# A change to a kernel

A Trainium2 kernel in raw Bass for eight cores. Each change is traced through the code before it is run; then its result is given, and at the end why.

## The inputs

From the reference program:

~~~python
D_MODEL = 1024
BATCH = 2
SEQ = 16384
DEPTH = 2
DEC_BATCH = 8
DEC_SEQ = 16
PAST_LEN = 1024
CHUNK = 64
WINDOW = 128
N_WIN_CHUNKS = WINDOW // CHUNK
HEAD_DIM = 64
N_Q_HEADS = 8
N_KV_HEADS = 2
GROUP = N_Q_HEADS // N_KV_HEADS
ATTN_WIDTH = N_Q_HEADS * HEAD_DIM
KV_WIDTH = N_KV_HEADS * HEAD_DIM
POOL_WINDOWS = (2, 4, 8, 16)
N_POOL_GROUPS = 4
POOL_WIDTH = 512
POOL_GROUP_DIM = POOL_WIDTH // N_POOL_GROUPS
POOL_MAXW = max(POOL_WINDOWS)
POOL_HIST = POOL_MAXW - 1
N_BRANCHES = 2
IN_WIDTH = ATTN_WIDTH + 2 * KV_WIDTH + POOL_WIDTH + N_BRANCHES * D_MODEL
D_FF = 2816
CONV_WIDTH = 3
CONV_HIST = CONV_WIDTH - 1
EPS = 1e-6
NEG_INF = -1e30
kernel_name = "hybrid_streaming_swa_pool_convffn_step"
def setup_inputs(seed: int = 0) -> dict:
    key = jax.random.key(seed)
    ks = jax.random.split(key, 24)
    def nrm(k, shape, scale):
        return jax.random.normal(k, shape, jnp.float32) * scale
    return {
        'x_prompt': nrm(ks[0], (BATCH, SEQ, D_MODEL), 1.0),
        'x_sample': nrm(ks[1], (DEC_BATCH, DEC_SEQ, D_MODEL), 1.0),
        'cache_k': nrm(ks[2], (DEPTH, DEC_BATCH, WINDOW, N_KV_HEADS, HEAD_DIM), 1.0),
        'cache_v': nrm(ks[3], (DEPTH, DEC_BATCH, WINDOW, N_KV_HEADS, HEAD_DIM), 1.0),
        'state_pool': nrm(ks[4], (DEPTH, DEC_BATCH, POOL_HIST, POOL_WIDTH), 1.0),
        'state_conv': nrm(ks[5], (DEPTH, DEC_BATCH, CONV_HIST, 2 * D_FF), 1.0),
        'norm_mix': 1.0 + nrm(ks[6], (DEPTH, D_MODEL), 0.05),
        'w_in': nrm(ks[7], (DEPTH, D_MODEL, IN_WIDTH), D_MODEL ** -0.5),
        'q_norm': 1.0 + nrm(ks[8], (DEPTH, HEAD_DIM), 0.05),
        'k_norm': 1.0 + nrm(ks[9], (DEPTH, HEAD_DIM), 0.05),
        'sinks': nrm(ks[10], (DEPTH, N_Q_HEADS), 1.0),
        'w_pool': nrm(ks[11], (DEPTH, N_POOL_GROUPS, POOL_GROUP_DIM, POOL_GROUP_DIM), POOL_GROUP_DIM ** -0.5),
        'pool_scale': 1.0 + nrm(ks[12], (DEPTH, POOL_WIDTH), 0.05),
        'w_br_attn': nrm(ks[13], (DEPTH, ATTN_WIDTH, D_MODEL), ATTN_WIDTH ** -0.5),
        'w_br_pool': nrm(ks[14], (DEPTH, POOL_WIDTH, D_MODEL), POOL_WIDTH ** -0.5),
        'gate_bias': nrm(ks[15], (DEPTH, N_BRANCHES, D_MODEL), 0.01),
        'w_out': nrm(ks[16], (DEPTH, D_MODEL, D_MODEL), D_MODEL ** -0.5),
        'norm_ffn': 1.0 + nrm(ks[17], (DEPTH, D_MODEL), 0.05),
        'w_up': nrm(ks[18], (DEPTH, D_MODEL, 2 * D_FF), D_MODEL ** -0.5),
        'conv_w': nrm(ks[19], (DEPTH, CONV_WIDTH, 2 * D_FF), CONV_WIDTH ** -0.5),
        'conv_b': nrm(ks[20], (DEPTH, 2 * D_FF), 0.01),
        'w_down': nrm(ks[21], (DEPTH, D_FF, D_MODEL), D_FF ** -0.5),
    }
~~~

## The kernel

This version passes the check below. Parts that the changes do not touch are left out, as marked.

~~~python
from contextlib import ExitStack
import numpy as np
import concourse.bass as bass
import concourse.mybir as mybir
from concourse.bass_utils import run_bass_kernel_spmd
F32 = mybir.dt.float32
BF16 = mybir.dt.bfloat16
ACTF = mybir.ActivationFunctionType
ALU = mybir.AluOpType
NCORES = 8
D = 1024
KT = 8
OWN = 4096
HALO = 384
TS = 16
TP = HALO + OWN
TT = TP + TS
EPS = 1e-6
DFF = 2816
NCH = 44
NJ = 22
PVL = 222
NXS = 4
NFG = 9
FW = 480
N0 = HALO + TS
NE = 194 + TS
MIX_UNITS = [("kv", 2048), ("q", 4096), ("pin", 4096), ("eg0", 4096), ("eg1", 4096), ("eg2", 4096), ("eg3", 4096),
             ("bra", 4096), ("brp", 4096), ("out0", 4096), ("out1", 4096)]
FFN_UNITS = [(f"up{f}", 4096) for f in range(11)] + [(f"dn{u}", 4096 if u < 5 else 2048) for u in range(6)]
UNITS = MIX_UNITS + FFN_UNITS
SIZE = dict(UNITS)
NU = len(UNITS)
UIDX = {n: i for i, (n, _) in enumerate(UNITS)}
OFF_G = [0, 8]
OFF_GB = 16
OFF_PS = 32
OFF_CW = [36, 80, 124]
OFF_CB = 168
OFF_GQ = 212
OFF_GK = 213
OFF_SK = 214
class Banks:
    def __init__(self, n=8):
        self.n = n
        self.clock = 0
        self.rel = {b: b - n for b in range(n)}
        self.busy = set()
        self.old = {}
    def get(self):
        b = min((b for b in range(self.n) if b not in self.busy), key=lambda x: self.rel[x])
        self.busy.add(b)
        return b
    def pair(self):
        c = [b for b in range(0, self.n, 2) if b not in self.busy and b + 1 not in self.busy]
        if not c:
            c = [b for b in range(self.n - 1) if b not in self.busy and b + 1 not in self.busy]
        b = min(c, key=lambda x: max(self.rel[x], self.rel[x + 1]))
        self.busy |= {b, b + 1}
        return b
    def put(self, *bs):
        for b in bs:
            self.clock += 1
            self.busy.discard(b)
            self.rel[b] = self.clock
# ... lines 66 to 122 left out
class Slots:
    def __init__(self):
        self.n = 0
        self.ends = {}
    def take(self, ended_by, slot=None):
        if slot is None:
            slot = self.n % NXS
            self.n += 1
        prev = self.ends.get(slot)
        self.ends[slot] = (f"xs{slot}", ended_by) if ended_by[0] == "st" else ("dve_xn", ended_by)
        return slot, prev
def order_of_work(mg, fg, nm):
    sl = Slots()
    out = []
    add = out.append
    ncast = [0]
    def cast():
        if ncast[0] < len(CASTS):
            add(("cast", ncast[0]))
            ncast[0] += 1
    def load(J, p, slot=None):
        J.slot[p], prev = sl.take((J.k, 2 * p + 1), slot)
        add(("load", J, p, prev))
    def rload(g, p, slot=None):
        g.slot[p], prev = sl.take(("st", g.k, p), slot)
        add(("rload", g, p, prev))
    def loads(J):
        for p in range(4):
            load(J, p)
    def scales(J):
        add(("root", J))
        for p in range(4):
            add(("scale", J, p))
    def projections(G, pooled=True):
        vs = [("v", G, t) for t in list(range(len(G.tiles))) + (["s"] if G.samp else [])]
        def p(j):
            return [("pin", G, j), ("win", G, j)] if pooled else []
        def d(j):
            return [("dT", G, j)] if pooled else []
        def q(c):
            return [("qk", G, c), ("sq", G, c)]
        return [q("k") + ([] if pooled else vs), p(3) + q(0) + [("rms", G, "k")], p(2) + q(1) + [("rms", G, 0)], p(1) + q(2) + [("rms", G, 1)] + d(3),
                q(3) + [("rms", G, 2)] + p(0), (vs[:2] if pooled else []) + [("rms", G, 3)] + (vs[2:] if pooled else []), d(2) + d(1) + d(0)
                + ([("pins", G)] if G.samp else []) + [("state", G)]]
    def att(G):
        n = len(G.att)
        steps = [[] for _ in range(2 * n + 1)]
        for a in range(n):
            steps[2 * a].append(("S", G, a))
            steps[2 * a + 1].append(("PV", G, a))
            steps[2 * a + 2].insert(0, ("T", G, a))
        return steps
    def att_close(*Gs):
        A = [(G, a) for G in Gs for a in range(len(G.att))]
        steps = []
        for i in range(len(A) + 2):
            steps.append(([("T",) + A[i - 2]] if 0 <= i - 2 < len(A) else []) + ([("PV",) + A[i - 1]] if 0 <= i - 1 < len(A) else [])
                         + ([("S",) + A[i]] if i < len(A) else []))
        return steps
    def att_wide(*Gs):
        A = [(G, a) for G in Gs for a in range(len(G.att))]
        steps = [[] for _ in range(2 * len(A) + 2)]
        for i, t in enumerate(A):
            steps[2 * i].append(("S",) + t)
            steps[2 * i + 2].insert(0, ("PV",) + t)
            steps[2 * i + 3].append(("T",) + t)
        return steps
    def mixer(l, i, steps):
        G, last = mg[l][i], i == 8
        job = nm[l, "f", 0] if last else nm[l, "m", i + 2] if l <= i <= 6 else None
        steps = list(steps)
        if last:
            for n in ("up0", "up1", "up2"):
                add(("wload", l, n))
        if job is not None:
            loads(job)
        for m in range(KT):
            add(("E", G, m))
            if steps:
                out.extend(steps.pop(0))
            if m in (1, 3, 5) and 1 <= i <= 7:
                cast()
            if job is not None:
                if 1 <= m <= 4:
                    add(("stat", job, m - 1))
                if m == 5:
                    add(("fold2", job))
                if m == 6:
                    add(("fold3", job))
            if last and m in (1, 3, 5):
                add(("wload", l, f"up{(m + 5) // 2}"))
                add(("wload", l, f"up{(m + 11) // 2}"))
        if last:
            add(("wload", l, "up9"))
            add(("wload", l, "up10"))
        if job is not None:
            scales(job)
        for p in range(4):
            rload(G, p)
        add(("F", G, 0, 0))
        while steps:
            out.extend(steps.pop(0))
        add(("F", G, 0, 1))
        for c in range(4):
            add(("Fx", G, c))
        add(("F", G, 1, 0))
        for c in range(4, 8):
            add(("Fx", G, c))
    def ffn_up(l, g, mid):
        for j in range(NJ):
            add(("up", g, j, 0))
            add(("up", g, j, 1))
            if j > 0:
                add(("gelu", g, j - 1))
            mid(j)
        add(("gelu", g, NJ - 1))
        if g.last or g.samp:
            add(("cstate", g))
    def ffn_down(l, g, job):
        add(("dn", g, 0, 0, 16))
        if job is not None:
            scales(job)
        for c in range(1, 4):
            add(("dn", g, c, 0, 16))
        for c in range(4):
            add(("dn", g, c, 16, NJ))
        for p in range(4):
            rload(g, p)
        for c in range(4):
            add(("dnx", g, c))
        for c in range(4, 8):
            add(("dn", g, c, 0, NJ))
        for c in range(4, 8):
            add(("dnx", g, c))
    def head():
        G0, G1, G2 = mg[0][0:3]
        n0, n1, n2 = (nm[0, "m", i] for i in range(3))
        for p in range(4):
            add(("x2k", n0, p))
        scales(n0)
        add(("xe", G0))
        for p in range(4):
            add(("x2k", n1, p))
        out.extend([("qk", G0, "k"), ("root", n1), ("sq", G0, "k"), ("scale", n1, 0)])
        out.extend([("v", G0, t) for t in (0, 1, 2, "s")])
        out.extend([("scale", n1, 1), ("scale", n1, 2), ("rms", G0, "k")])
        for c in range(4):
            out.extend([("qk", G0, c), ("sq", G0, c)] + ([("rms", G0, c - 1)] if c else []))
        out.extend([("scale", n1, 3), ("qk", G1, "k"), ("sq", G1, "k"), ("rms", G0, 3), ("v", G1, 0), ("v", G1, 1), ("rms", G1, "k"),
                    ("v", G1, 2), ("v", G1, 3), ("wpt", 0)])
        steps = att_wide(G0)
        def piece(*stages):
            out.extend(stages)
            if steps:
                out.extend(steps.pop(0))
        piece(("qk", G1, 0), ("sq", G1, 0))
        piece(("pin", G0, 3), ("win", G0, 3), ("pin", G0, 2), ("win", G0, 2))
        add(("rms", G1, 0))
        piece(("qk", G1, 1), ("sq", G1, 1))
        add(("dT", G0, 3))
        piece(("pin", G0, 1), ("win", G0, 1), ("pin", G0, 0), ("win", G0, 0))
        out.extend([("rms", G1, 1), ("dT", G0, 2)])
        piece(("qk", G1, 2), ("sq", G1, 2))
        add(("dT", G0, 1))
        piece(("pin", G1, 3), ("win", G1, 3))
        out.extend([("rms", G1, 2), ("dT", G0, 0)])
        piece(("qk", G1, 3), ("sq", G1, 3))
        piece(("pin", G1, 2), ("win", G1, 2))
        out.extend([("rms", G1, 3), ("pins", G0), ("state", G0), ("dT", G1, 3)])
        steps = att_wide(G1)
        piece(("pin", G1, 1), ("win", G1, 1))
        add(("pin", G1, 0))
        for f in range(4):
            add(("fold", 0, f))
        add(("win", G1, 0))
        steps = steps[1:]
        for j in (2, 1, 0):
            steps[6 - 2 * j] = steps[6 - 2 * j] + [("dT", G1, j)]
        return steps
    def change():
        g = fg[0][8]
        G0, G1, G2 = mg[1][0:3]
        n0, n1, n2 = (nm[1, "m", i] for i in range(3))
        def mid(j):
            if j == 0:
                loads(n1)
            if 1 <= j <= 4:
                add(("stat", n1, j - 1))
            if j == 6:
                add(("fold2", n1))
            if j == 7:
                add(("fold3", n1))
            if j == 8:
                scales(n1)
            if j == 10:
                loads(n0)
            if j in (11, 13, 15, 17):
                add(("stat", n0, (j - 11) // 2))
            if j == 18:
                add(("fold2", n0))
            if j == 19:
                add(("fold3", n0))
            if j in (3, 5, 7):
                add(("wload", 1, {3: "kv", 5: "q", 7: "pin"}[j]))
            if j == 13:
                add(("exp", 1))
        ffn_up(0, g, mid)
        add(("tables", 1))
        scales(n0)
        load(n2, 0, 4)
        load(n2, 1, 5)
        for p in projections(G1, False):
            out.extend(p)
        for c in range(4):
            add(("dn", g, c, 0, NJ))
        rload(g, 0, 0)
        rload(g, 1, 1)
        load(n2, 2, 2)
        load(n2, 3, 3)
        for c in range(4):
            add(("dnx", g, c))
        add(("xe", G0))
        for p in projections(G0):
            out.extend(p)
        for p in range(4):
            if p < 3:
                add(("pin", G1, 3 - p))
            add(("stat", n2, p))
        add(("wpt", 1))
        steps = att_close(G0, G1)
        for c in range(4, 8):
            add(("dn", g, c, 0, 11))
            out.extend(steps.pop(0))
            if c == 4:
                add(("fold2", n2))
            if c == 5:
                rload(g, 2, 0)
                rload(g, 3, 1)
            if c == 6:
                add(("fold3", n2))
                out.extend([("win", G1, 3), ("win", G1, 2), ("win", G1, 1)])
            add(("dn", g, c, 11, NJ))
        for c in range(4, 8):
            add(("dnx", g, c))
        scales(n2)
        for n in ("eg0", "brp", "bra", "eg1", "out0", "eg2", "eg3", "out1"):
            add(("wload", 1, n))
        add(("dT", G1, 3))
        *parts, rest = projections(G2)
        for p in parts:
            if p[0][0:2] == ("pin", G2):
                if p[0][2] == 3:
                    out.extend([("dT", G1, 2), ("pin", G1, 0), ("win", G1, 0)])
                if p[0][2] == 2:
                    add(("dT", G1, 1))
                if p[0][2] == 1:
                    add(("dT", G1, 0))
            out.extend(p)
            if steps:
                out.extend(steps.pop(0))
        while steps:
            out.extend(steps.pop(0))
        for f in range(4):
            add(("fold", 1, f))
        out.extend(rest)
    for l in range(2):
        begun = head() if l == 0 else []
        for i in range(9):
            steps = begun if i == 0 else att(mg[l][i + 1]) if i < 8 else []
            mixer(l, i, steps)
            if l <= i <= 6:
                for p in projections(mg[l][i + 2]):
                    out.extend(p)
        add(("corr", l))
        for g in fg[l]:
            if l == 0 and g.last:
                change()
                continue
            job = None if g.last else nm[l, "f", g.i + 1]
            def mid(j):
                if g.i == 0 and j % 2 == 0 and j >= 10:
                    add(("wload", l, f"dn{j // 2 - 5}"))
                if l == 0 and g.i > 0 and j in (2, 6, 10):
                    cast()
                if job is not None:
                    if j == 9:
                        loads(job)
                    if j in (11, 13, 15, 17):
                        add(("stat", job, (j - 11) // 2))
                    if j == 18:
                        add(("fold2", job))
                    if j == 20:
                        add(("fold3", job))
            ffn_up(l, g, mid)
            ffn_down(l, g, job)
    return out
CASTS = [(0, n) for n, _ in FFN_UNITS] + [(1, n) for n, _ in UNITS]
BASE = 16512
END = 229344
def build(marks, final):
    nc = bass.Bass("TRN2", target_bir_lowering=False)
    def din(name, shape, dt=F32):
        return nc.dram_tensor(name, list(shape), dt, kind="ExternalInput").ap()
    def dout(name, shape, dt=F32):
        return nc.dram_tensor(name, list(shape), dt, kind="ExternalOutput").ap()
    xT = din("xT", [KT, 128, TT])
    x0p = din("x0p", [4, 128, 2, N0])
    wun = din("wun", [2 * NU, 128, 4096])
    wpt_d = din("wpt", [2, 128, 512])
    pvec = din("pvec", [128, 2 * PVL])
    expA_d = din("expA", [128, 8, 128])
    expB_d = din("expB", [128, 8, 128])
    invc_d = din("invc", [128, 4, 16])
    ident_d = din("ident", [128, 128])
    hv_d = din("hv", [128, 1])
    ckT_d = din("ckT", [2, 128, 128])
    cktm_d = din("cktm", [2, 128, 128])
    cv_d = din("cv", [2, 128, 2, 64])
    sph_d = din("sph", [2, 128, 4, 16])
    scT_d = din("scT", [2, 128, NCH, 2])
    yT_o = dout("yT", [KT, 128, OWN + TS])
    kTo_o = dout("kTo", [2, 128, 128])
    vo_o = dout("vo", [2, 128, 128])
    po_o = dout("po", [2, 128, 4, 16])
    co_o = dout("co", [2, 128, NCH, 2])
    kTs_o = dout("kTs", [2, 128, TS])
    kcp_o = dout("kcp", [2, 128 - TS, 128])
    vs_o = dout("vs", [2, 128, 128])
    ps_o = dout("pso", [2, 128, 4, 16])
    cs_o = dout("cso", [2, 128, NCH, 2])
    xm = [nc.dram_tensor(f"xm{l}", [KT, 128, TT], F32, kind="Internal").ap() for l in range(2)]
    x1 = nc.dram_tensor("x1", [KT, 128, TT], F32, kind="Internal").ap()
    wb = nc.dram_tensor("wb", [2 * NU, 128, 4096], BF16, kind="Internal").ap()
    with ExitStack() as es:
        off = {}
        def tile(name, shape, dt, at_):
            n = (int(np.prod(shape[1:])) * (4 if dt == F32 else 2) + 31) // 32 * 32
            off[name] = (at_, at_ + n)
            assert at_ + n <= END, name
            return nc.alloc_sbuf_tensor_at(name, list(shape), dt, offset=at_)
        top = [BASE]
        def sb(name, shape, dt):
            t = tile(name, shape, dt, top[0])
            top[0] = off[name][1]
            return t
        pv = sb("pv", [128, 2 * PVL], F32)
        hgb = sb("hgb", [128, 32], F32)
        esink = sb("esink", [128, 16], F32)
        epst = sb("epst", [128, 1], F32)
# ... lines 472 to 488 left out
        def mixw(n):
            wt[n] = sb("w_" + n, [128, SIZE[n]], BF16)
        mixw("kv")
        mixw("q")
        mixw("pin")
        xn1 = sb("xn1", [128, KT, 512], BF16)
        dT1 = sb("dT1", [128, 4, 512], BF16)
        aT1 = sb("aT1", [128, 4, 512], BF16)
        expAB = [sb(f"exp{i}", [128, 8, 128], F32) for i in range(2)]
        PT = [sb(f"PT{i}", [128, 2, 1024], BF16) for i in range(2)]
        pinb = [sb(f"pinb{i}", [128, 528], F32) for i in range(3)]
        win = [sb(f"win{i}", [128, 528], F32) for i in range(2)]
        atok = [sb(f"atok{i}", [128, 512], BF16) for i in range(2)]
        kT = [sb(f"kT{i}", [128, 512], BF16) for i in range(2)]
# ... lines 503 to 535 left out
        M = off["mixT"][0]
# ... lines 537 to 556 left out
        psb = es.enter_context(nc.psum_tensor("psb", [128, 8, 512], F32))
        def pvc(l, o, n=1):
            return pv[:, l * PVL + o: l * PVL + o + n]
        def wv(n, k):
            return wt[n][:, 0:SIZE[n]].rearrange("p (k c) -> p k c", k=k)
        mg = [mixer_groups(l) for l in range(2)]
        fg = [ffn_groups(l) for l in range(2)]
        xn, aT, dT = [xn0, xn1], [aT0, aT1], [dT0, dT1]
        for l in range(2):
            for g in mg[l]:
# ... lines 567 to 570 left out
                g.off = g.qo = 0
                g.eA, g.eD, g.eM, g.q = aT[b], dT[b], mixT, qT
                if g.i == 0:
                    g.off = g.qo = g.C0
# ... lines 575 to 580 left out
                g.att = []
                for t, c in enumerate(g.tiles):
                    q0 = max(g.C0 - c, 0)
                    if q0 >= 128 or (g.i == 0 and t == 0):
# ... lines 585 to 596 left out
        for l in range(2):
            for g in mg[l]:
                J = nm[l, "m", g.i] = Norm()
# ... lines 600 to 602 left out
            for g in fg[l]:
                J = nm[l, "f", g.i] = Norm()
# ... lines 605 to 612 left out
        AG = order_of_work(mg, fg, nm)
        dram = {"xT": xT, "x1": x1, "xm0": xm[0], "xm1": xm[1]}
        def stored_by(src, t, n):
            if src == "xT":
                return []
            gs, segs = (mg[int(src[2])], "rsegs") if src[1] == "m" else (fg[0], "osegs")
            return [g for g in gs for (a, b, u) in (g.rsegs if segs == "rsegs" else g.osegs) if u < t + n and t < u + b - a]
        def rows(x, p, t, n):
            return x[2 * p:2 * p + 2, :, t:t + n].rearrange("k p t -> p k t")
        sems, value, bank = {}, {}, {}
        def sem(name):
            if name not in sems:
                sems[name] = es.enter_context(nc.semaphore(name))
            return sems[name]
        def up(name, key, n=1):
            value[name] = value.get(name, 0) + n
            marks[name, key] = value[name]
            return sem(name), n
        def at(name, key):
            assert not final or (name, key) in marks, (name, key)
            return sem(name), marks.get((name, key), 0)
        sq_turn = {it[1:]: i for i, it in enumerate([it for it in AG if it[0] == "sq"])}
        sq_at = list(sq_turn)
        pin_turn = {it[1:]: i for i, it in enumerate([it for it in AG if it[0] == "pin"])}
        pin_at = list(pin_turn)
        pb_at = [x for x in pin_at if x[0] is not mg[0][0]]
        pb_turn = {x: i for i, x in enumerate(pb_at)}
        def pin_tile(G, j):
            return pq0[:, j, :] if G is mg[0][0] else pinb[pb_turn[G, j] % 3]
        att_turn = {it[1:]: i for i, it in enumerate([it for it in AG if it[0] == "S"])}
        mix_turn = {it[1:]: i for i, it in enumerate([it for it in AG if it[0] == "E"])}
        mix_at = list(mix_turn)
        G0_, GL = mg[0][0], mg[0][8]
        def span_of(G, c):
            return 0 if c == "k" else G.C0
        def flat(G):
            return G.i < 2 + G.l
        PB = Banks()
        def pe(e):
            def take(key, *ended):
                b = PB.get()
                bank[key] = b
                old = PB.old.get(b)
                PB.old[b] = ended
                return b, old
            def sum_squares(J, kk):
                e.wait_ge(*at("dve_x2" if J.keep == 0 and kk % 2 else "act_x2", (J.k, kk)))
                e.matmul(out=psb[:, bank["n", J.k], J.A:J.B], lhsT=onesf[:, :], rhs=sqx[kk % 3][:, J.A:J.B],
                         start=kk == 0, stop=kk == 7).then_inc(*up("pe_x2", (J.k, kk)))
            e.wait_ge(*at("dve_const", 0))
            for it in AG:
# ... lines 664 to 682 left out
                elif k == "qk":
# ... lines 684 to 696 left out
                    X, O = (G.X, 0) if c == "k" else (G.eX, G.off)
# ... lines 698 to 705 left out
                    if c == "k" and G is G0_:
                        sum_squares(mg[0][1].J, KT - 1)
                elif k == "rms":
                    c = it[2]
                    a, s = span_of(G, c), sq_turn[G, c] % 2
                    b, old = take(("rms", G.k, c), "act_ln", (G.k, c))
                    if old:
                        e.wait_ge(*at(*old))
# ... lines 714 to 718 left out
                elif k == "v":
# ... lines 720 to 729 left out
                    PB.put(b)
                elif k == "pin":
                    j = it[2]
                    a = 0 if G.own else G.C0 - 16
                    w = wv("pin", 8)
                    name = "dve_dT" if not flat(G) else "act_pinS" if G.samp else "act_pin"
                    b, old = take(("pin", G.k, j), name, (G.k, j))
                    if old:
                        e.wait_ge(*at(*old))
# ... lines 739 to 747 left out
                    if flat(G):
                        PB.put(b)
                elif k == "dT":
                    if not flat(G):
                        PB.put(bank["pin", G.k, it[2]])
                elif k == "S":
                    a = it[2]
# ... lines 755 to 757 left out
                    if nkc == TS:
                        e.wait_ge(*at("kcache", G.l))
                    for X, (kx, nk) in enumerate(((kp, 128), (kc, nkc))):
                        b = PB.pair()
                        bank["s", G.k, a, X] = b
# ... lines 763 to 922 left out
        def act(e):
# ... lines 924 to 930 left out
            for it in AG:
# ... lines 932 to 977 left out
                elif k == "sq":
# ... lines 979 to 988 left out
                    e.activation(out=sq[n % 2][:, a:G.N], in_=psb[:, bank["qk", G.k, c], a:G.N],
                                 func=ACTF.Square).then_inc(*up("act_sq", (G.k, c)))
                elif k == "rms":
                    c = it[2]
                    a, n = span_of(G, c), sq_turn[G, c]
# ... lines 994 to 996 left out
                    r = srt[n % 2][:, a:G.N]
                    e.activation(out=r, in_=psb[:, bank["rms", G.k, c], a:G.N], func=ACTF.Ln, bias=epst[:, 0:1],
                                 scale=1.0).then_inc(*up("act_ln", (G.k, c)))
                    e.wait_ge(*at("act_ln", (G.k, c)))
                    e.activation(out=r, in_=r, func=ACTF.Exp, scale=-0.5).then_inc(*up("act_rt", (G.k, c)))
                elif k == "pin":
                    j = it[2]
                    pb, b = pin_tile(G, j), bank["pin", G.k, j]
                    if pb_turn.get((G, j), 0) >= 3:
                        P, pj = pb_at[pb_turn[G, j] - 3]
                        e.wait_ge(*at("dve_dT", (P.k, pj)))
                        e.wait_ge(*at("pool_ph", (P.k, pj)))
                    e.wait_ge(*at("pe_pin", (G.k, j)))
                    if G.own:
# ... lines 1011 to 1072 left out
                elif k == "wload":
                    l, n = it[1:]
                    i = l * NU + UIDX[n]
                    if n == "up0":
                        e.wait_ge(*at("pe_out", (mg[l][7].k, 7)))
                        e.wait_ge(*at("dve_res", (mg[l][7].k, 7)))
                        e.wait_ge(*at("pool_ph", (mg[l][8].k, 0)))
                        for st in ("st_kp", "st_ph", "st_kn", "st_pss"):
                            e.wait_ge(*at(st, l))
# ... lines 1082 to 1084 left out
                    elif n == "dn0":
                        e.wait_ge(*at("pe_out", (mg[l][8].k, 7)))
                    elif n in ("kv", "q", "pin"):
                        e.wait_ge(*at("pe_up", ("0f8", {"kv": 1, "q": 3, "pin": 5}[n], 1)))
                    elif n == "eg0":
                        e.wait_ge(*at("dve_xn", (mg[1][2].k, 3)))
# ... lines 1091 to 1104 left out
        def add_squares(e, J, p):
            for h in range(2):
                kk = 2 * p + h
                if kk == 0:
                    continue
                e.wait_ge(*at("act_x2", (J.k, kk)))
                if kk > 1:
                    e.wait_ge(*at(f"{J.adds}_x2s", (J.k, kk - 1)))
                e.tensor_tensor(out=sqx[0][:, J.A:J.B], in0=sqx[0][:, J.A:J.B], in1=sqx[1 + kk % 2][:, J.A:J.B],
                                op=ALU.add).then_inc(*up(f"{J.adds}_x2s", (J.k, kk)))
        def halves_of_sum(e, J):
            A, B = J.A, J.B
            e.wait_ge(*at("act_fold", (J.k, 1)))
            e.tensor_tensor(out=sqx[0][:, A:B], in0=sqx[0][:, A:B], in1=sqx[1][:, A:B],
                            op=ALU.add).then_inc(*up(f"{J.adds}_hl", (J.k, "sum")))
            if J in norm_before:
                e.wait_ge(*at("pe_norm", norm_before[J].k))
            e.wait_ge(*at(f"{J.adds}_hl", (J.k, "sum")))
            e.tensor_copy(out=nhl[:, 1, A:B], in_=sqx[0][:, A:B]).then_inc(*up(f"{J.adds}_hl", (J.k, "high")))
            e.wait_ge(*at(f"{J.adds}_hl", (J.k, "high")))
            e.tensor_tensor(out=nhl[:, 0, A:B], in0=sqx[0][:, A:B], in1=nhl[:, 1, A:B],
                            op=ALU.subtract).then_inc(*up(f"{J.adds}_hl", (J.k, "sub")))
        def dve(e):
# ... lines 1128 to 1135 left out
            for it in AG:
# ... lines 1137 to 1169 left out
                elif k == "rms":
                    c = it[2]
                    r, b = srt[sq_turn[G, c] % 2], bank["qk", G.k, c]
                    if c == "k" and G.i >= 3:
                        P = mg[G.l][G.i - 1]
# ... lines 1175 to 1188 left out
                elif k == "v":
# ... lines 1190 to 1192 left out
                    if t == 0 and G.i >= 3:
                        P = mg[G.l][G.i - 1]
# ... lines 1195 to 1202 left out
                    e.tensor_copy(out=dst, in_=src.rearrange("p (g d) -> p g d", g=2)).then_inc(*up("dve_v", (G.k, t)))
                elif k == "dT":
                    j = it[2]
                    n = G.N if G.own else G.PE - G.C0
                    pb, cur = pin_tile(G, j), win[win_last[G, j]]
                    src = pb[:, 16:16 + n] if flat(G) else psb[:, bank["pin", G.k, j], 0:n]
                    o = G.eD[:, j, G.C0 - G.off:G.PE - G.off]
                    e.wait_ge(*at("pool_win", (G.k, j, j)))
# ... lines 1211 to 1222 left out
                    ins.then_inc(*up("dve_dT", (G.k, j)))
                elif k == "pins":
                    e.wait_ge(*at("c_sph", G.l))
                    e.tensor_copy(out=pS0[:, :, 0:16], in_=sph[G.l][:, :, :]).then_inc(*up("dve_ph", G.k))
# ... lines 1227 to 1269 left out
                elif k == "PV":
                    a = it[2]
                    n, pi, b = G.att[a][1], att_turn[G, a] % 2, bank["pv", G.k, a]
                    O = psb[0:n, b:b + 2, 0:260].rearrange("p g (h e) -> p g h e", h=4)
# ... lines 1274 to 1355 left out
                        else:
                            ins = e.tensor_tensor(out=x, in0=psb[:, b, a:z], in1=x, op=ALU.add)
                    ins.then_inc(*up("dve_dn", (G.k, m)))
        win_first, win_last = {}, {}
        z = 0
        for (G, j) in pin_at:
            win_first[G, j] = 1 - z
            z = win_last[G, j] = (1 - z + j) % 2
        def first_load(e, n, parts=1):
            h = SIZE[n] // parts
            for i in range(parts):
                e.dma_start(out=wt[n][:, i * h:(i + 1) * h], in_=wun[UIDX[n], :, i * h:(i + 1) * h]).then_inc(*up(f"w0_{n}_{'ab'[i]}" if parts > 1 else "w0_" + n, 0, 16))
        def pool(e):
            first_load(e, "kv")
            for b in range(2):
                e.memset(Vw[b][:, :, :, 64:66], 1.0)
            e.memset(Vcache[:, :, 64:66], 1.0)
            e.memset(Vsam[:, :, 64:66], 1.0)
            e.wait_ge(*at("c_hv", 0))
            e.tensor_copy(out=Vg0[:, :, :, 64:66].rearrange("p t g e -> p (t g) e"),
                          in_=hvt[:, 0:1].unsqueeze(1).to_broadcast([128, 6, 2])).then_inc(*up("pool_ones", 0))
            e.wait_ge(*at("xst1_0", 0))
            first_load(e, "q", 2)
            first_load(e, "pin", 2)
            e.dma_start(out=ident[:], in_=ident_d).then_inc(*up("c_ident", 0, 16))
            e.dma_start(out=kcache[:], in_=ckT_d[0]).then_inc(*up("kcache", 0, 16))
            e.dma_start(out=Vcache[:, :, 0:64], in_=cv_d[0]).then_inc(*up("Vcache", 0, 16))
            for n in ("brp", "eg0", "bra", "eg1", "eg2", "eg3"):
                first_load(e, n)
            e.wait_ge(*at("dve_xn", (mg[0][1].k, 7)))
            first_load(e, "out0")
            for it in AG:
                k, G = it[0], it[1]
                if k == "load" and G.zero is not None:
                    J, p, prev = it[1:]
                    if prev:
                        e.wait_ge(*at(*prev))
                    e.memset(xs[J.slot[p]][:, :, J.zero[0]:J.zero[1]], 0.0).then_inc(*up("pool_zero", (J.k, p)))
                elif k == "stat" and G.adds == "pool":
                    add_squares(e, G, it[2])
                elif k == "fold2" and G.adds == "pool":
                    halves_of_sum(e, G)
                elif k == "win":
                    j = it[2]
                    i = pin_turn[G, j]
                    pb, n = pin_tile(G, j), G.N if G.own else G.PE - G.C0
                    if G.own:
                        P = mg[G.l][G.i - 1]
                        if pb_turn[G, j] >= 3:
                            Q, qj = pb_at[pb_turn[G, j] - 3]
                            e.wait_ge(*at("dve_dT", (Q.k, qj)))
                        e.wait_ge(*at("pool_ph", (P.k, j)))
                        e.tensor_copy(out=pb[:, 0:16], in_=phist[:, j, :]).then_inc(*up("pool_h0", (G.k, j)))
                        e.wait_ge(*at("pool_h0", (G.k, j)))
                    e.wait_ge(*at("act_pin", (G.k, j)))
                    cur, z = pb, win_first[G, j]
                    for s in range(j + 1):
                        d, lo = 1 << s, 16 - sum(1 << u for u in range(s + 1, j + 1))
                        if s == 1 and i > 0:
                            Q, qj = pin_at[i - 1]
                            e.wait_ge(*at("dve_dT", (Q.k, qj)))
                        if s == 0 and i > 1:
                            Q, qj = pin_at[i - 2]
                            e.wait_ge(*at("dve_dT", (Q.k, qj)))
                        if s == 0 and i > 0:
                            Q, qj = pin_at[i - 1]
                            e.wait_ge(*at("pool_win", (Q.k, qj, qj)))
                        if s > 0:
                            e.wait_ge(*at("pool_win", (G.k, j, s - 1)))
                        e.tensor_tensor(out=win[z][:, lo:16 + n], in0=cur[:, lo:16 + n], in1=cur[:, lo - d:16 + n - d],
                                        op=ALU.add).then_inc(*up("pool_win", (G.k, j, s)))
                        cur, z = win[z], 1 - z
                    if G.l == 1 and G.i == 0 and j == 3:
                        e.wait_ge(*at("st_ph", 0))
                    e.tensor_copy(out=phist[:, j, :], in_=pb[:, n:n + 16]).then_inc(*up("pool_ph", (G.k, j)))
                elif k == "E" and G.l == 0 and G.i == 0 and it[2] == 0:
                    e.wait_ge(*at("dve_dT", (G.k, 0)))
                    first_load(e, "out1")
                elif k == "cast":
                    n = it[1]
                    l, u = CASTS[n]
                    i = l * NU + UIDX[u]
                    if n >= 4:
                        e.wait_ge(*at(f"cast{n % 4}", CASTS[n - 4]))
                    e.dma_start(out=wb[i, :, 0:SIZE[u]], in_=wun[i, :, 0:SIZE[u]]).then_inc(*up(f"cast{n % 4}", (l, u), 16))
                elif k == "corr":
                    l = it[1]
                    w0, w1, hs = pvc(l, OFF_CW[0], NCH), pvc(l, OFF_CW[1], NCH), hists[l]
                    e.wait_ge(*at("c_hist", l))
                    e.tensor_tensor(out=corr[:, :, 0], in0=hs[:, :, 0], in1=w0, op=ALU.mult)
                    e.tensor_tensor(out=corr[:, :, 1], in0=hs[:, :, 1], in1=w0, op=ALU.mult)
                    e.tensor_tensor(out=ctmp[:, :], in0=hs[:, :, 1], in1=w1, op=ALU.mult).then_inc(*up("pool_cm", l))
                    e.wait_ge(*at("pool_cm", l))
                    e.tensor_tensor(out=corr[:, :, 0], in0=corr[:, :, 0], in1=ctmp[:, :], op=ALU.add).then_inc(*up("pool_cs", l))
                    e.wait_ge(*at("pool_cs", l))
                elif k == "up" and G.samp:
                    j, h = it[2:]
                    u = (uv if h else ug)[((G.l * NFG + G.i) * NJ + j) % 3][:, G.n + 2:G.n + 4]
                    e.wait_ge(*at("dve_tap", (G.k, j, h)))
                    e.tensor_tensor(out=u, in0=u, in1=corr[:, h * NJ + j, :], op=ALU.add).then_inc(*up("pool_corr", (G.k, j, h)))
                elif k == "gelu" and it[2] < NJ - 2:
                    j = it[2]
                    n = ((G.l * NFG + G.i) * NJ + j) % 3
                    if j == 0 and G.i > 0:
                        e.wait_ge(*at("pe_dn", (fg[G.l][G.i - 1].k, 7)))
                    if G.samp:
                        e.wait_ge(*at("pool_corr", (G.k, j, 1)))
                    e.wait_ge(*at("dve_tap", (G.k, j, 1)))
                    e.wait_ge(*at("act_gelu", (G.k, j)))
                    e.tensor_tensor(out=actT[:, j, 0:G.NN], in0=ug[n][:, 0:G.NN], in1=uv[n][:, 0:G.NN],
                                    op=ALU.mult).then_inc(*up("pool_mul", (G.k, j)))
                elif k == "tables":
                    e.wait_ge(*at("pe_up", ("0f8", NJ - 1, 1)))
                    e.dma_start(out=kcache[:], in_=ckT_d[1]).then_inc(*up("kcache", 1, 16))
                    e.dma_start(out=Vcache[:, :, 0:64], in_=cv_d[1]).then_inc(*up("Vcache", 1, 16))
                    for b in range(2):
                        e.memset(Vw[b][:, :, :, 64:66], 1.0)
                    e.memset(Vcache[:, :, 64:66], 1.0)
                    e.memset(Vsam[:, :, 64:66], 1.0)
                    e.memset(Vg0[:, 2, :, 64:66], 1.0)
                    e.tensor_copy(out=Vg0[:, 0:2, :, 64:66].rearrange("p t g e -> p (t g) e"),
                                  in_=hvt[:, 0:1].unsqueeze(1).to_broadcast([128, 4, 2])).then_inc(*up("pool_ones", 1))
        def sp(e):
            e.dma_start(out=pv[:, 0:PVL], in_=pvec[:, 0:PVL]).then_inc(*up("c_pv", 0, 16))
            e.dma_start(out=xst[0][:, 0:2, :], in_=x0p[0]).then_inc(*up("xst0_0", 0, 16))
            e.dma_start(out=xst[0][:, 4:6, :], in_=x0p[2]).then_inc(*up("xst0_2", 0, 16))
            e.dma_start(out=hvt[:], in_=hv_d).then_inc(*up("c_hv", 0, 16))
            e.dma_start(out=xst[1][:, 0:2, :], in_=rows(xT, 0, HALO, 512)).then_inc(*up("xst1_0", 0, 16))
            e.dma_start(out=xst[1][:, 4:6, :], in_=rows(xT, 2, HALO, 512)).then_inc(*up("xst1_2", 0, 16))
            e.wait_ge(*at("c_pv", 0))
            e.dma_start(out=pv[:, PVL:], in_=pvec[:, PVL:]).then_inc(*up("c_pv", 1, 16))
            e.dma_start(out=invc[:], in_=invc_d).then_inc(*up("c_invc", 0, 16))
            e.dma_start(out=wraw[:], in_=wpt_d[0]).then_inc(*up("c_wpt", 0, 16))
            e.dma_start(out=sph[0][:], in_=sph_d[0]).then_inc(*up("c_sph", 0, 16))
            e.wait_ge(*at("c_sph", 0))
            e.dma_start(out=sph[1][:], in_=sph_d[1]).then_inc(*up("c_sph", 1, 16))
            e.wait_ge(*at("w0_q_a", 0))
            for i, d in enumerate((expA_d, expB_d)):
                e.dma_start(out=expAB[i][:], in_=d).then_inc(*up(f"exp{i}", 0, 16))
            for it in AG:
                k, G = it[0], it[1]
                if k == "load":
                    J, p, prev = it[1:]
                    s = J.slot[p]
                    if J.k == "0m2" and p == 0:
                        e.wait_ge(*at("w0_eg0", 0))
                    if prev:
                        e.wait_ge(*at(*prev))
                    if s >= NXS and p == 0:
                        e.wait_ge(*at("pe_up", ("0f8", NJ - 1, 1)))
                        e.wait_ge(*at("pool_mul", ("0f8", NJ - 3)))
                        e.wait_ge(*at("dve_mul", ("0f8", NJ - 1)))
                    for (a, b, t) in J.segs:
                        for g in stored_by(J.src, t, b - a):
                            e.wait_ge(*at(f"xs{g.slot[p]}", ("st", g.k, p)))
                        e.dma_start(out=xs[s][:, :, a:b], in_=rows(dram[J.src], p, t, b - a)).then_inc(*up(f"xs{s}", ("ld", J.k, p), 16))
                elif k == "rload":
                    g, p, prev = it[1:]
                    s = g.slot[p]
                    if prev:
                        e.wait_ge(*at(*prev))
                    src, segs = ("xT" if g.l == 0 else "x1", g.rsegs) if isinstance(g, Group) else (f"xm{g.l}", g.osegs)
                    for (a, b, t) in segs:
                        for h in stored_by(src, t, b - a):
                            e.wait_ge(*at(f"xs{h.slot[p]}", ("st", h.k, p)))
                        e.dma_start(out=xs[s][:, :, a:b], in_=rows(dram[src], p, t, b - a)).then_inc(*up(f"xs{s}", ("rl", g.k, p), 16))
                elif k == "Fx" and it[2] % 2:
                    p = it[2] // 2
                    s = G.slot[p]
                    e.wait_ge(*at("dve_res", (G.k, it[2])))
                    for (a, b, t) in G.rsegs:
                        e.dma_start(out=rows(xm[G.l], p, t, b - a), in_=xs[s][:, :, a:b]).then_inc(*up(f"xs{s}", ("st", G.k, p), 16))
                elif k == "dnx":
                    m = it[2]
                    p, h = m // 2, m % 2
                    s = G.slot[p]
                    if G.l == 1 and G.last:
                        if h == 0:
                            e.wait_ge(*at("dve_dn", (G.k, m)))
                            e.dma_start(out=yT_o[m, :, G.t0 - HALO:G.t0 - HALO + G.n], in_=xs[s][:, 0, 0:G.n]).then_inc(
                                *up(f"xs{s}", ("st", G.k, p), 16))
                    elif h == 1:
                        e.wait_ge(*at("dve_dn", (G.k, m)))
                        for (a, b, t) in G.osegs:
                            o = rows(x1, p, t, b - a) if G.l == 0 else rows(yT_o, p, t - HALO, b - a)
                            e.dma_start(out=o, in_=xs[s][:, :, a:b]).then_inc(*up(f"xs{s}", ("st", G.k, p), 16))
                elif k == "state":
                    if G.samp:
                        e.wait_ge(*at("dve_qk", (G.k, "k")))
                        e.dma_start(out=kTs_o[G.l], in_=kn32s[:, :]).then_inc(*up("st_kn", G.l, 16))
                        e.wait_ge(*at("dve_pss", G.k))
                        e.dma_start(out=ps_o[G.l], in_=pss[:, :, :]).then_inc(*up("st_pss", G.l, 16))
                    if G.last:
                        e.wait_ge(*at("dve_qk", (G.k, "k")))
                        e.dma_start(out=kTo_o[G.l], in_=kn32p[:, :]).then_inc(*up("st_kp", G.l, 16))
                        e.wait_ge(*at("pool_ph", (G.k, 0)))
                        e.dma_start(out=po_o[G.l], in_=phist[:, :, :]).then_inc(*up("st_ph", G.l, 16))
                elif k == "v" and (it[2] == "s" or (G.last and it[2] == 3)):
                    t = it[2]
                    e.wait_ge(*at("dve_v", (G.k, t)))
                    o = vs_o[G.l, 128 - TS:128, :] if t == "s" else vo_o[G.l]
                    e.dma_start(out=o, in_=o32[0:TS if t == "s" else 128, :]).then_inc(*up("st_o32", (G.k, t), 16))
                elif k == "cstate":
                    if G.last:
                        e.wait_ge(*at("act_st", (G.k, NJ - 1, 1)))
                        e.dma_start(out=co_o[G.l], in_=hpo[:, :, :]).then_inc(*up("st_hp", G.l, 16))
                    else:
                        e.wait_ge(*at("act_st", (G.k, NJ - 1, 1)))
                        e.dma_start(out=cs_o[G.l], in_=hso[:, :, :]).then_inc(*up("st_hs", G.l, 16))
                elif k == "F" and G.l == 0 and G.i == 0 and it[2:] == (0, 0):
                    for l in range(2):
                        if l:
                            e.wait_ge(*at("c_hist", 0))
                        e.dma_start(out=hists[l][:], in_=scT_d[l]).then_inc(*up("c_hist", l, 16))
                        e.dma_start(out=vs_o[l, 0:128 - TS, :], in_=cv_d[l, TS:128].rearrange("s g d -> s (g d)")).then_inc(*up("st_dd", 0, 16))
                        e.dma_start(out=kcp_o[l], in_=cktm_d[l, TS:128, :]).then_inc(*up("st_dd", 0, 16))
                elif k == "exp":
                    e.wait_ge(*at("pe_up", ("0f8", 11, 1)))
                    for i, d in enumerate((expA_d, expB_d)):
                        e.dma_start(out=expAB[i][:], in_=d).then_inc(*up(f"exp{i}", 1, 16))
                elif k == "tables":
                    e.wait_ge(*at("pe_up", ("0f8", NJ - 1, 1)))
                    e.dma_start(out=wraw[:], in_=wpt_d[1]).then_inc(*up("c_wpt", 1, 16))
# ... lines 1579 to 1587 left out
def build_nc():
    marks = {}
    build(marks, False)
    return build(marks, True)
def _fm(a, k):
    C = a.shape[1]
    return np.ascontiguousarray(a.reshape(k, 128, C).transpose(1, 0, 2)).reshape(128, k * C)
def _pack_units(w_in, w_br_attn, w_br_pool, w_out, w_up, w_down):
    out = np.zeros((2 * NU, 128, 4096), np.float32)
    def put(l, n, a):
        out[l * NU + UIDX[n], :, 0:a.shape[1]] = a
    for l in range(2):
# ... lines 1600 to 1602 left out
        put(l, "q", _fm(q, 8))
        put(l, "pin", _fm(wi[:, 768:1280], 8))
        for mp in range(4):
            g0 = wi[:, 1280 + mp * 256: 1280 + (mp + 1) * 256]
# ... lines 1607 to 1636 left out
def _const_tables():
# ... lines 1638 to 1648 left out
    t = np.arange(16)
    for g, w in enumerate((2, 4, 8, 16)):
        inv_any[:, g, :] = 1.0 / w
        inv_first[:, g, :] = 1.0 / np.minimum(t + 1, w)
    return expA, expB, ident, inv_any, inv_first
_NC_CACHE = {}
def kernel(x_prompt, x_sample, cache_k, cache_v, state_pool, state_conv,
# ... lines 1656 to 1663 left out
    B = x_prompt.shape[0]
# ... lines 1665 to 1689 left out
    R = res.results
# ... lines 1691 to 1698 left out
    def kfix(a):
        return np.ascontiguousarray(a.transpose(0, 2, 1)).reshape(2, a.shape[2], 2, 64)
    def pfix(a):
        return np.ascontiguousarray(a[:, :, :, 1:16].transpose(0, 3, 2, 1)).reshape(2, 15, 512)
    def cfix(a):
        return np.ascontiguousarray(a.transpose(0, 3, 2, 1)).reshape(2, 2, NCH * 128)
# ... lines 1705 to 1717 left out
~~~

## The check

Each version is built for the chip and then run in the instruction-level simulator with its race detector on. The run must end, and the outputs must be finite and agree with the reference within bounds. A version can fail by a data race, a semaphore race, a deadlock, NaN or inf, wrong values, a read of memory that it has not written, or a refusal by the build. The simulator fills memory that was never written with NaN and refuses most reads of bytes that still belong to an earlier tile.

## Change 1, to the kernel above

~~~diff
--- before.py
+++ after.py
@@ -284,20 +284,17 @@
         out.extend([("rms", G1, 1), ("dT", G0, 2)])
         piece(("qk", G1, 2), ("sq", G1, 2))
         add(("dT", G0, 1))
-        piece(("pin", G1, 3), ("win", G1, 3))
+        piece(("pin", G1, 3))
         out.extend([("rms", G1, 2), ("dT", G0, 0)])
         piece(("qk", G1, 3), ("sq", G1, 3))
-        piece(("pin", G1, 2), ("win", G1, 2))
-        out.extend([("rms", G1, 3), ("pins", G0), ("state", G0), ("dT", G1, 3)])
+        piece(("pin", G1, 2))
+        out.extend([("rms", G1, 3), ("pins", G0), ("state", G0)])
         steps = att_wide(G1)
-        piece(("pin", G1, 1), ("win", G1, 1))
-        add(("pin", G1, 0))
+        piece(("pin", G1, 1))
         for f in range(4):
             add(("fold", 0, f))
-        add(("win", G1, 0))
         steps = steps[1:]
-        for j in (2, 1, 0):
-            steps[6 - 2 * j] = steps[6 - 2 * j] + [("dT", G1, j)]
+        steps[6] = steps[6] + [("win", G1, 3), ("win", G1, 2), ("win", G1, 1)]
         return steps
     def change():
         g = fg[0][8]
@@ -391,7 +388,10 @@
             steps = begun if i == 0 else att(mg[l][i + 1]) if i < 8 else []
             mixer(l, i, steps)
             if l <= i <= 6:
-                for p in projections(mg[l][i + 2]):
+                for n, p in enumerate(projections(mg[l][i + 2])):
+                    if i == 0:
+                        out.extend({1: [("dT", mg[0][1], 3), ("pin", mg[0][1], 0), ("win", mg[0][1], 0), ("dT", mg[0][1], 2)],
+                                    2: [("dT", mg[0][1], 1)], 3: [("dT", mg[0][1], 0)]}.get(n, []))
                     out.extend(p)
         add(("corr", l))
         for g in fg[l]:
@@ -1498,7 +1498,7 @@
                     J, p, prev = it[1:]
                     s = J.slot[p]
                     if J.k == "0m2" and p == 0:
-                        e.wait_ge(*at("w0_eg0", 0))
+                        e.wait_ge(*at("w0_brp", 0))
                     if prev:
                         e.wait_ge(*at(*prev))
                     if s >= NXS and p == 0:
~~~

### Trace

1. The diff, in order.
 - `head()`: `("win", G1, 3)`, `("win", G1, 2)`, `("win", G1, 1)`, all four `("dT", G1, j)` and `("pin", G1, 0)`/`("win", G1, 0)` leave their places. The three wins go at the end of `steps[6]`. This touches, among others, `pinb`, `win`, `phist`, `dT1`, one PSUM bank, and semaphores `act_pin`, `pool_win`, `pool_ph`, `pool_h0`, `dve_dT`.
 - Main loop, i = 0: dT 3, pin 0, win 0, dT 2 of G1 come before part 1 of G2's projections, dT 1 before part 2, dT 0 before part 3.
 - `sp`: the first load of "0m2" waits on `w0_brp` instead of `w0_eg0`.

2. Python. The condition `l <= i` makes i = 0 possible only for l = 0, so the stages are added once, for `mg[0][1]`. With four attention tiles `att_wide(G1)` has 10 lists. `piece` pops index 0 (S0), and `steps[1:]` drops the empty index 1. Eight remain: PV0+S1, T0, PV1+S2, T1, PV2+S3, T2, PV3, T3. Index 6 exists (the old code indexed it too) and is emitted after E m = 6. The tile count is set in lines partly left out.

3. Turn numbers. Pins run G0 3,2,1,0 (turns 0–3), G1 3,2,1 (4–6), then G1 0 (7) before `p(3)` of G2 (8). The sequence is the old one, so `win_first`, `win_last` and the `pinb` slots are unchanged. Slots: G1 3→0, 2→1, 1→2, 0→0, G2 3→1, 2→2, 1→0, 0→1. Each stage still occurs once, so every mark exists.

4. Does ACT overwrite a `pinb` slot that is still wanted? Pin G1 0 (pb turn 3) waits `dve_dT` and `pool_ph` of (G1, 3). Pin G2 3 waits on (G1, 2), G2 2 on (G1, 1), G2 1 on (G1, 0). Each awaited dT is placed just ahead of that pin. The longer life of slots 0–2 is thereby covered, and the low 16 columns are protected by Pool's own `e.wait_ge(*at("dve_dT", (Q.k, qj)))`.

5. The `win` pair. Buffer reuse at s = 0 waits for dT of turn i−2 and the last `pool_win` of i−1; s = 1 waits for dT of i−1. These waits are by turn and the turns did not move, so overwriting is ordered. What did move is how far ahead in the list the awaited dT lies, so the question is a cycle.

6. Deadlock, Pool's view. Win G1 3 (turn 4): s = 0 waits dT(G0,1), s = 1 waits dT(G0,0); both are in `head()` already. Win G1 2 (turn 5): s = 1 waits dT(G1,3), which now sits after mixer 0. Pool therefore stops there through E m = 7, F, Fx and part 0 of the projections. Which work in that span needs Pool? The norm job's `stat` items are at m = 1..4 and `fold2` at m = 5, all before the wins of m = 6. So even with `J.adds` equal to "pool", `add_squares` and `halves_of_sum` are ahead. `fold3`, `scale`, `F` and `Fx` have no Pool branch, casts start at i = 1, and `first_load(e, "out1")` is at E m = 0. Nothing printed waits on a Pool action inside the span.

7. The chain resolves as follows. DVE reaches dT(G1,3), which needs `pool_win` (G1,3,3), already done. Pool then finishes win G1 2 and takes win G1 1 (turn 6), whose s = 1 needs dT(G1,2). Of Pool, DVE's dT(G1,2) needs only `pool_win` (G1,2,2). Between the two dTs, ACT's pin G1 0 needs dT(G1,3) and `pool_ph` (G1,3), both earlier. Win G1 0 (turn 7, s = 0 only) needs dT(G1,2). No ring.

8. Next group. Win G2 3 (turn 8): s = 0 needs dT(G1,1), at part 2; s = 1 needs dT(G1,0), at part 3. DVE reaches those after rms k and rms 0 of G2, which depend on PE and ACT. dT(G1,1) needs `pool_win` (G1,1,1) and dT(G1,0) needs (G1,0,0), both ahead of win G2 3 on Pool. ACT's pin G2 2 needs (G1,1), available at that point; pin G2 1 needs dT(G1,0) and `pool_ph` (G1,0), also ahead. The first dT of G2, j = 3, closes part 3, after all of them. No cycle.

9. `phist`. Win G2 3 waits `pool_ph` (G1,3) before copying history. Pool's order G1 3,2,1,0 then G2 keeps each column's write ahead of its next read, with a semaphore wait. Closed.

10. Data read by the late pin G1 0: `xn1`. Mixer 0's job is nm[0,"m",2], for G2, with the other parity buffer; `xn1` is still needed by E of G1 in mixer 1, and its next writer is that mixer's scales. The Trainium skill says matmuls finish in program order, so a guard on E(G1) covers this pin too. The guard itself is in left-out lines. `dT1` is read only by mixer 1's E, after dT(G1,0), still the last of the four.

11. PSUM. `flat(G)` holds for G1 (1 < 2), so its pin takes a bank and puts it straight back under `act_pin`; dT does not put. Just before part 1 only G2's "qk k" bank is held, from part 0, then pin G1 0 comes and goes before pin G2 3 is taken, so the peak count does not rise. `PB.old` makes the next user wait on `act_pin` (G1,0). The least-recently-released order does shift, so later `get()` and `pair()` choices differ; `pair()` falls back to any adjacent two. A shape with no adjacent pair would raise at build. That cannot be enumerated from the printed lines, but nothing printed adds a held bank.

12. `fold` now runs before pin G1 0 and without win G1 0 between. Its bodies are left out; printed names connect it to the `wpt` tables and weights rather than to `pinb`.

13. `w0_brp` for `w0_eg0`. Could the old wait have guarded memory? Pool issues brp and eg0 consecutively in `for n in ("brp", "eg0", ...)` after the same waits (`c_hv`, `xst1_0`). So brp's completion implies the same earlier Pool work as eg0's, apart from eg0's own bytes in `w_eg0`. The load writes `xs`, not that weight tile, and `prev` still guards slot reuse. DMA completion order does not matter to this argument. `w0_brp` gets one increment of 16 with an exact wait, so no foreign increment can meet it.

14. Forecast. Arithmetic is unchanged and every reuse wait goes by turn. The riskiest access is ACT's late `pinb[0]` write for pin G1 0, closed by `e.wait_ge(*at("dve_dT", (P.k, pj)))` and `e.wait_ge(*at("pool_ph", (P.k, pj)))`, with dT(G1,3) listed just ahead. The riskiest wait is Pool's win G1 2 on a dT after mixer 0, closed because `fold2` comes at m = 5, before it. Residual doubt is the shifted bank assignment and the left-out bodies. A pass is expected.

Verdict before the run: it passes the check (chance of passing: 86 in 100).

### Result

The version failed with a data race.

~~~text
RaceCondition: Single-core race (core 0)
WRITE(w_out1_123) without proper synchronization with prior op READ(pq0_136) which is Pool instruction #38, but this WRITE is only synchronized with Pool instructions through #37. The current op is SDMA packets on SWDGE queue 0 (qPoolDynamic) engines 0,1,2,3,4,5,6,7,8,9,10,11,12,13,14,15 (#15 on engine 0).
Prior Instruction I-35030 :  PL TensorCopy out=[dt.float32@phist_100_set:[[64, 128], [1, 16]]] in=[dt.float32@pq0_136_set+194:[[840, 128], [1, 16]]]  update:S[pool_ph]++1
Current Instruction I-35032 :  PL DMACopy out=[dt.bfloat16@w_out1_123_set:[[4096, 128], [1, 4096]]] in=[dt.float32@wun_set+5242880:[[4096, 128], [1, 4096]]] queue=qPoolDynamic mode=Copy oob_is_err=True cce_op=AluOpType.bypass single_packet=False ant_dge_precooked=False  update:S[w0_out1]+=16
~~~

## Trying a fix

Pool's `phist` copy (#38) reads `pq0` from element 194: `pb[:, n:n + 16]` with n = 194, j = 0, in win (G0, 0). The `w_out1` DMA overwrites those bytes, ordered only through #37. `first_load(e, "out1")` waits `dve_dT` (G0, 0), which follows the `pool_win` add but not the copy. Before, win (G1, 0) stood ahead and waited `pool_ph` (G0, 0). Change 1 moved every G1 win behind E m = 0. The load therefore needs that wait itself; moving the wins back would undo the change. Win (G1, 2) also waited `dve_dT` (G1, 3), listed after DVE's pins of G0. That order is lost too; `dve_pss` of G0 restores part of it. Whether pins touches these bytes rests on left-out lines, so this part is precautionary.

~~~diff
--- before.py
+++ after.py
@@ -1431,4 +1431,6 @@
                 elif k == "E" and G.l == 0 and G.i == 0 and it[2] == 0:
                     e.wait_ge(*at("dve_dT", (G.k, 0)))
+                    e.wait_ge(*at("pool_ph", (G.k, 0)))
+                    e.wait_ge(*at("dve_pss", G.k))
                     first_load(e, "out1")
                 elif k == "cast":
~~~

The load now follows the last Pool copy out of `pq0` and the part of DVE's pins work up to `dve_pss`. Both producers are listed before E of G0, and the `pool_ph` copy is already behind Pool, so no cycle is expected. Slots, banks and space are unchanged. The remaining risk is that other tiles under `w_out1` lost an ordering formerly gained through dT (G1, 2), or that a different moved stage hides a second race in left-out lines. Chance of passing: 82 in 100.

The patched version passed the check.

The run confirms that the two waits together clear the race; the patched version was not run on a chip. The message and the printed copy show that `pool_ph` (G0, 0) cures the reported race. The `dve_pss` wait is a guess at left-out lines and adds order that nothing printed calls for. It restores only the order after the part of DVE's pins of G0 up to `dve_pss`. The load's former order after dT (G1, 3) and dT (G1, 2), the latter through the waits of wins (G1, 1) and (G1, 0), stays unrestored, and the run reported no race from that. The change itself is kept.

## Why change 1 failed

The deciding rule is the one in the message: the `w_out1` WRITE must be synchronized with Pool instruction #38, and Pool's list order alone does not do that. Before the change the `pool_ph` (G0, 0) wait of win (G1, 0) was among the waits of the G1 wins that protected the DMA, only because those stages were listed ahead of the load.

The trace in hindsight. Step 6 missed it. It noted "`first_load(e, "out1")` is at E m = 0" but tested that line only for a cycle, never for what it overwrites or which of the moved waits had preceded it. Step 9 looked at `pool_ph` only as order on `phist`. What it says of `phist` holds, but the same copy also reads `pq0`, whose bytes an asynchronous DMA overwrites next, and the step does not look at that.

The printed code was enough to raise it. `pin_tile` gives `pq0[:, j, :]` for G0, and the load's own `dve_dT` (G0, 0) wait hints that `out1` lies over something that this dT uses. Listing the moved wins' waits would have shown `pool_ph` (G0, 0) going behind the load. Step 14's "every reuse wait goes by turn" is therefore false: this reuse depended on list position. The argument against a deadlock in steps 6 to 8 holds, and the patched version ran to its end.

To carry over. When stages move later in a queue's list, list the waits they carry and check each DMA they are moved past. Every earlier compute access of the DMA's destination must still be known complete when the DMA is issued, by a wait or an explicit drain; a wait may be on that access or on something ordered after its completion. A wait on a consumer of an earlier Pool result does not cover a later Pool copy.
